# A change to a kernel

A Trainium2 kernel in Tile. Each change is traced through the code before it is run; then its result is given, and at the end why.

## The inputs

From the reference program:

~~~python
D_MODEL = 2048
BATCH = 1
SEQ = 256
DEPTH = 2
GRID_W = 64
CTX_LEN = 256
EPS = 1e-6
NA_HEADS = 8
NA_HEAD_DIM = 128
WIN_R = 8
WIN_C = 16
MLA_HEADS = 8
MLA_Q_RANK = 512
MLA_KV_RANK = 512
MLA_NOPE_DIM = 128
MLA_ROPE_DIM = 64
MLA_V_DIM = 128
MLA_SCALE = (MLA_NOPE_DIM + MLA_ROPE_DIM) ** -0.5
Q_BLOCK = 128
ROPE_BASE = 10000.0
DN_QK_HEADS = 16
DN_V_HEADS = 32
DN_K_DIM = 128
DN_V_DIM = 128
CONV_K = 5
CHUNK = 64
NA_WIDTH = NA_HEADS * NA_HEAD_DIM
MLA_WIDTH = MLA_HEADS * MLA_V_DIM
AB_MIX_WIDTH = NA_WIDTH + MLA_WIDTH
AB_SPLITS = (NA_WIDTH, NA_WIDTH, NA_WIDTH, MLA_Q_RANK, MLA_KV_RANK, MLA_ROPE_DIM, AB_MIX_WIDTH)
AB_IN_WIDTH = sum(AB_SPLITS)
DN_QK_WIDTH = DN_QK_HEADS * DN_K_DIM
DN_MIX_WIDTH = DN_V_HEADS * DN_V_DIM
DN_CONV_WIDTH = 2 * DN_QK_WIDTH + DN_MIX_WIDTH
DN_SPLITS = (DN_CONV_WIDTH, DN_MIX_WIDTH, 2 * DN_V_HEADS, 2 * DN_V_HEADS)
DN_IN_WIDTH = sum(DN_SPLITS)
F32 = jnp.float32
kernel_name = 'hybrid_na_mla_gdn_prefix_trunk'
def setup_inputs(seed: int = 0) -> dict:
    key = jax.random.key(seed)
    ks = iter(jax.random.split(key, 32))
    nrm = lambda shape, scale: jax.random.normal(next(ks), shape, F32) * scale
    ne, no = (DEPTH + 1) // 2, DEPTH // 2
    d = D_MODEL
    dt = jnp.exp(jax.random.uniform(next(ks), (no, 2, DN_V_HEADS), F32, minval=float(np.log(1e-3)), maxval=float(np.log(1e-1))))
    return {
        'x': nrm((BATCH, SEQ, d), 1.0),
        'c': nrm((BATCH, d), 1.0),
        'ctx': nrm((BATCH, CTX_LEN, d), 1.0),
        'c_ctx': nrm((d,), 1.0),
        'ab_w_mod': nrm((ne, d, 3 * d), d ** -0.5),
        'ab_b_mod': nrm((ne, 3 * d), 0.02),
        'ab_norm': 1.0 + nrm((ne, d), 0.1),
        'ab_w_in': nrm((ne, d, AB_IN_WIDTH), d ** -0.5),
        'ab_rpb': nrm((ne, NA_HEADS, 2 * WIN_R - 1, 2 * WIN_C - 1), 0.5),
        'ab_q_norm': 1.0 + nrm((ne, MLA_Q_RANK), 0.1),
        'ab_w_qb': nrm((ne, MLA_Q_RANK, MLA_HEADS * (MLA_NOPE_DIM + MLA_ROPE_DIM)), MLA_Q_RANK ** -0.5),
        'ab_kv_norm': 1.0 + nrm((ne, MLA_KV_RANK), 0.1),
        'ab_w_kvb': nrm((ne, MLA_KV_RANK, MLA_HEADS * (MLA_NOPE_DIM + MLA_V_DIM)), MLA_KV_RANK ** -0.5),
        'ab_w_out': nrm((ne, AB_MIX_WIDTH, d), AB_MIX_WIDTH ** -0.5),
        'dn_w_mod': nrm((no, d, 3 * d), d ** -0.5),
        'dn_b_mod': nrm((no, 3 * d), 0.02),
        'dn_norm': 1.0 + nrm((no, d), 0.1),
        'dn_w_in': nrm((no, d, DN_IN_WIDTH), d ** -0.5),
        'dn_conv': nrm((no, CONV_K, DN_CONV_WIDTH), CONV_K ** -0.5),
        'dn_a_log': jnp.log(jax.random.uniform(next(ks), (no, 2, DN_V_HEADS), F32, minval=1.0, maxval=16.0)),
        'dn_dt_bias': dt + jnp.log(-jnp.expm1(-dt)),
        'dn_o_norm': 1.0 + nrm((no, DN_V_DIM), 0.1),
        'dn_w_out': nrm((no, DN_MIX_WIDTH, d), DN_MIX_WIDTH ** -0.5),
        'final_norm': 1.0 + nrm((d,), 0.1),
    }
def setup_inputs(seed=0):
    import zlib
    import numpy as np
    out = dict(_drawn_inputs(seed))
    spreads = {}
    factors = {'ab_b_mod': 3.918,
     'ab_q_norm': 8.0,
     'ab_kv_norm': 4.017,
     'ab_rpb': 3.858,
     'dn_b_mod': 4.105}
    for name, (base, spread) in spreads.items():
        noise = np.random.default_rng([zlib.crc32(name.encode()), seed]).standard_normal(out[name].shape)
        drawn = base * np.exp(spread * noise) if base else spread * noise
        out[name] = __import__('jax').numpy.asarray(drawn.astype(out[name].dtype))
    for name, factor in factors.items():
        out[name] = (out[name] * factor).astype(out[name].dtype)
    return out
~~~

## The kernel

This version passes the check below. Parts that the changes do not touch are left out, as marked.

~~~python
import math
from contextlib import ExitStack, nullcontext
import concourse.bass as bass
import concourse.tile as tile
from concourse import mybir
from concourse._compat import with_exitstack
F32 = mybir.dt.float32
F32R = mybir.dt.float32r
AF = mybir.ActivationFunctionType
ALU = mybir.AluOpType
AX = mybir.AxisListType
PSUM = bass.MemoryType.PSUM
D = 2048
KT = 16
S = 256
T = 512
EPS = 1e-6
NA_SCALE = 128 ** -0.5
MLA_SCALE = 192 ** -0.5
NEG = -1.0e30
@with_exitstack
def trunk_kernel(ctx: ExitStack, tc: tile.TileContext, g):
    nc = tc.nc
    V, A, PE, P = nc.vector, nc.scalar, nc.tensor, nc.gpsimd
    const = ctx.enter_context(tc.tile_pool(name="const", bufs=1))
    wp = ctx.enter_context(tc.tile_pool(name="wp", bufs=2))
    big = ctx.enter_context(tc.tile_pool(name="big", bufs=1))
    dram = ctx.enter_context(tc.tile_pool(name="dram", bufs=1, space=bass.MemoryType.DRAM))
    mmp = ctx.enter_context(tc.tile_pool(name="mmp", bufs=2, space=PSUM))
    def mm_tile():
        return mmp.tile([128, T], F32, name="mm", tag="mm")
    def scratch(name, shape):
        return dram.tile(shape, F32, name=name, tag=name)
    def cst(name, shape, src=None):
        t = const.tile(shape, F32, name=name, tag=name)
        if src is not None:
            nc.scalar.dma_start(t, src)
        return t
    cc = cst("cc", [128, KT, 2], g["cond"])
    ident = cst("ident", [128, 128], g["ident"])
    ones = cst("ones", [128, 128])
    V.memset(ones, 1.0)
    half = cst("half", [128, 4])
    V.memset(half, -0.5)
    root = cst("root", [128, 4])
    V.memset(root, 0.5)
    epsv = cst("epsv", [128, 4])
    V.memset(epsv, EPS)
    vecs = cst("vecs", [128, 16 * 3 + 8 + 48 * 2 + 1], g["vecs"])
    ab_gain, dn_gain, f_gain = vecs[:, 0:16], vecs[:, 16:32], vecs[:, 32:48]
    q_gain, kv_gain = vecs[:, 48:52], vecs[:, 52:56]
    ab_bmod, dn_bmod = vecs[:, 56:104], vecs[:, 104:152]
    o_gain = vecs[:, 152:153]
    mods = [cst(f"mod{l}", [128, 48, 2]) for l in range(2)]
    Am = [cst(f"Am{l}", [128, KT, 2]) for l in range(2)]
    def load_raw(src, n=1024):
        raw = wp.tile([128, 1024], F32, name="raw", tag="raw", bufs=4)
        nc.sync.dma_start(raw[:, :n], src)
        return raw
    def split(raw, m=1024):
        hi = wp.tile([128, 1024], F32R, name="whi", tag="whi", bufs=3)
        lo = wp.tile([128, 1024], F32R, name="wlo", tag="wlo", bufs=3)
        A.copy(hi[:, :m], raw[:, :m])
        V.tensor_tensor(lo[:, :m], raw[:, :m], hi[:, :m].bitcast(F32), op=ALU.subtract)
        return hi, lo
    def load_split(src, n=2048):
        return [split(load_raw(src[:, c:min(n, c + 1024)], min(1024, n - c)), min(1024, n - c))
                for c in range(0, n, 1024)]
    def dense(ps, w, off, kt, xh, xl, k0=0, sl=slice(0, T), first=True, last=True):
        for k in range(kt):
            c = off + k * 128
            wh, wl = w[c // 1024]
            c = slice(c % 1024, c % 1024 + 128)
            PE.matmul(ps, wh[:, c], xh[:, k0 + k, sl], start=first and k == 0, stop=False)
            PE.matmul(ps, wh[:, c], xl[:, k0 + k, sl], start=False, stop=False)
            end = PE.matmul(ps, wl[:, c], xh[:, k0 + k, sl], start=False, stop=last and k == kt - 1)
        return end.ins
    def dense2(ps, w, off, kt, x, k0=0, first=True, last=True):
        p2 = ps.rearrange("p (c s) -> p c s", c=2)
        for k in range(kt):
            c = off + k * 128
            wh, wl = w[c // 1024]
            c = slice(c % 1024, c % 1024 + 128)
            start, stop = first and k == 0, last and k == kt - 1
            if stop:
                PE.matmul(p2[:, 0], wl[:, c], x[:, 0, k0 + k], start=False, stop=False)
            PE.matmul(p2, wh[:, c], x[:, :, k0 + k], start=start, stop=stop)
            if not stop:
                PE.matmul(p2[:, 0], wl[:, c], x[:, 0, k0 + k], start=False, stop=False)
    def sliced(wsrc, units, k0, n, xh, xl, pst, first, last):
        m = 128 * n
        raw = wp.tile([128, 1024], F32, name="raw", tag="raw", bufs=4)
        for e in range(2):
            nc.sync.dma_start(raw[:, m * e:m * e + m], wsrc[units[e]][:, 128 * k0:128 * k0 + m])
        w = split(raw, 2 * m)
        for e in range(2):
            dense(pst[e], [w], m * e, n, xh, xl, k0=k0, first=first, last=last)
    mod_loads = []
    def adaln(l, ps, pm, tp, order, bufs=3, after=None):
        wm, bmod, gain = ((g["ab_wm"], ab_bmod, ab_gain), (g["dn_wm"], dn_bmod, dn_gain))[l]
        for f0, n in order:
            ch, m = f0 // 4, 128 * n
            pmod = ps.tile([128, 512], F32, name="pmod", tag=pm[0], bufs=1)
            for kg in range(4):
# ... lines 105 to 107 left out
                if half == 0:
                    raw = [tp.tile([128, 1024], F32, name="mraw", tag="mraw", bufs=bufs) for _ in range(4 * m // w)]
# ... lines 110 to 121 left out
            acc = tp.tile([128, 512], F32, name="macc", tag="mraw", bufs=bufs)
            V.tensor_copy(acc[:, :m], pmod[:, :m])
            pt = ps.tile([128, 4, 128], F32, name="pmt", tag=pm[1], bufs=1)
# ... lines 125 to 135 left out
    def adaln_lanes(l, ps, pm, tp, chunks, after=None):
        wm, bmod, gain = ((g["ab_wm"], ab_bmod, ab_gain), (g["dn_wm"], dn_bmod, dn_gain))[l]
        for ch in chunks:
            acc = tp.tile([128, 2, 512], F32, name="lacc", tag="lacc", bufs=1)
            for kg in range(4):
                for i in range(2):
                    raw = tp.tile([128, 2, 512], F32, name="mraw", tag="mraw", bufs=3)
                    with tc.issue_after(after) if after else nullcontext():
                        nc.sync.dma_start(raw, wm[ch, kg].rearrange("p (q c) -> p q c", q=4)[:, 2 * i:2 * i + 2])
                    for q in range(2):
                        k = 4 * kg + 2 * i + q
                        for s in range(2):
                            if k == 0:
                                V.tensor_scalar(acc[:, s], raw[:, q], cond[:, k, s:s + 1], None, op0=ALU.mult)
                            else:
                                V.scalar_tensor_tensor(acc[:, s], raw[:, q], cond[:, k, s:s + 1], acc[:, s],
                                                       op0=ALU.mult, op1=ALU.add)
                    if i == 0 or kg < 3:
                        yield
            pt = ps.tile([128, 4, 2], F32, name="pml", tag=pm, bufs=1)
            for j in range(4):
                for s in range(2):
                    PE.matmul(pt[:, j, s:s + 1], acc[:, s, j * 128:j * 128 + 128], ones[:, 0:1], start=True, stop=True)
            f = slice(4 * ch, 4 * ch + 4)
            md = mods[l][:, f]
            V.tensor_tensor(md, pt, bmod[:, f].unsqueeze(2).broadcast_to([128, 4, 2]), op=ALU.add)
            if 4 <= ch < 8:
                f = slice(4 * ch - 16, 4 * ch - 12)
                V.tensor_scalar(Am[l][:, f], md, 1.0, None, op0=ALU.add)
                V.tensor_tensor(Am[l][:, f], Am[l][:, f], gain[:, f].unsqueeze(2).broadcast_to([128, 4, 2]), op=ALU.mult)
            yield
    def steps(it, n=1000):
        for _ in range(n):
            if next(it, it) is it:
                break
    def rstd_bcast(squares, nb, dim, ps, tag, tp, sq_tag="sq"):
        ss = ps.tile([128, 4], F32, name="ss", tag=tag, bufs=1)
        for tb in range(nb):
            for i, t in enumerate(squares[tb]):
                PE.matmul(ss[:, tb:tb + 1], t, ones[:, 0:1], start=i == 0, stop=i == len(squares[tb]) - 1)
        ms = tp.tile([128, 4], F32, name="ms", tag="ms")
        V.tensor_scalar(ms[:, :nb], ss[:, :nb], 1.0 / dim, EPS, op0=ALU.mult, op1=ALU.add)
        rs = tp.tile([128, 4], F32, name="rs", tag="rs")
        P.tensor_tensor(rs[:, :nb], ms[:, :nb], half[:, :nb], op=ALU.pow)
        dg = tp.tile([128, 4, 128], F32, name="dg", tag=sq_tag)
        rb = ps.tile([128, 512], F32, name="rb", tag=tag, bufs=1)
        for tb in range(nb):
            V.tensor_scalar(dg[:, tb], ident, rs[:, tb:tb + 1], None, op0=ALU.mult)
            PE.matmul(rb[:, tb * 128:(tb + 1) * 128], ones, dg[:, tb], start=True, stop=True)
        return rb
    def blocks_of(*tiles, n=T):
        return [[t[:, c:c + 128] for t in tiles] for c in range(0, n, 128)]
    def add_squares(acc, srcs, first, tp, n=T, sq_tag="sq", last=False):
        sq = acc if first else tp.tile([128, T], F32, name="sq", tag=sq_tag)
        m = n // len(srcs)
        for i, x in enumerate(srcs):
            A.activation(sq[:, i * m:(i + 1) * m], x, AF.Square)
        if not first and not last:
            V.tensor_tensor(acc[:, :n], acc[:, :n], sq[:, :n], op=ALU.add)
        return sq
    def modulate(l, src, rb, hh, hl, tp, ks=range(KT)):
        for k in ks:
            h = tp.tile([128, T], F32, name="mh", tag="mh", bufs=3)
# ... lines 199 to 210 left out
    def parts_tile(name):
        return big.tile([128, 2, KT, T], F32R, name=name, tag="hx")
    hx = parts_tile("hx")
    hh, hl = hx[:, 0], hx[:, 1]
    x1d = scratch("x1d", [128, KT, S])
    wab = g["ab_w"]
    abx = tc.alloc_tile_pool(name="abx", bufs=1)
    cond = abx.tile([128, KT, 32], F32, name="cond", tag="cond")
    xA = abx.tile([128, KT, S], F32, name="xA", tag="xA")
    xB = abx.tile([128, KT, S], F32, name="xB", tag="xB")
    NS, NP, MB = 16, 4, 7
    TR = 2
    with tc.tile_pool(name="s0", bufs=2) as tp, tc.tile_pool(name="s0p", bufs=1, space=PSUM) as ps:
        V.memset(cond, 0.0)
        A.activation(cond[:, :, 0:2], cc, AF.Silu)
        xs = ((xA, g["xT"]), (xB, g["cT"]))
        for j in range(0, KT, 4):
            for x, src in xs:
                nc.sync.dma_start(x[:, j:j + 4], src[:, j:j + 4])
        xq = tp.tile([128, 6, 4, S], F32, name="xq", tag="zs", bufs=1)
        sums = [xq[:, 0], xq[:, 1]]
        for j in range(0, KT, 4):
            for i, (x, _) in enumerate(xs):
                sq = xq[:, i if j == 0 else 2 + (j // 2 + i) % 4]
                A.activation(sq, x[:, j:j + 4], AF.Square)
                if j > 0:
                    V.tensor_tensor(sums[i], sums[i], sq, op=ALU.add)
        for t in sums:
            V.tensor_tensor(t[:, 0:2], t[:, 0:2], t[:, 2:4], op=ALU.add)
            V.tensor_tensor(t[:, 0], t[:, 0], t[:, 1], op=ALU.add)
        rb = rstd_bcast([b for t in sums for b in blocks_of(t[:, 0], n=S)], 4, D, ps, "pz3", tp)
        rbs = tp.tile([128, T], F32, name="rbs", tag="rbs", bufs=1)
        V.tensor_copy(rbs, rb)
        pz = [ps.tile([128, T], F32, name=f"pz{i}", tag=f"pz{i}") for i in range(NP)]
        zs = tp.tile([128, NS - NP, T], F32, name="zs", tag="zs", bufs=1)
        GROUPS = [(0, 1), (1, 1), (2, 2),(4,2),(6,2), (8, 4), (12, 4)]
        def mods_of(j):
            k0, n = GROUPS[j]
            return adaln(0, ps, ("pmod", "aux"), tp, [(k0, n), (16 + k0, n)], bufs=MB)
        def modulate_of(j, r=rbs):
            k0, n = GROUPS[j]
            modulate(0, lambda k, s: (xA, xB)[s][:, k], r, hh, hl, tp, range(k0, k0 + n))
# ... lines 253 to 270 left out
        go = [abx.tile([128, KT, S], F32, name="goA", tag="xA"), abx.tile([128, KT, S], F32, name="goB", tag="xB")]
# ... lines 272 to 275 left out
    with tc.tile_pool(name="ab", bufs=2, reuse_waits="tile") as tp, \
            tc.tile_pool(name="abp", bufs=2, space=PSUM, reuse_waits="tile") as ps:
        u, last_mm = NS, None
        mr = tc.alloc_tile_pool(name="mr", bufs=2)
        def later(pool, parts, after=None):
            for l, chunks, lanes in parts:
                if lanes:
                    yield from adaln_lanes(l, ps, "pm", pool, chunks, after)
                else:
                    yield from adaln(l, ps, ("pm", "pm"), pool, [(4 * ch, 4) for ch in chunks], after=after)
        ahead, pace = later(mr, ((0, range(8, 12), 1), (1, (0, 1), 1))), 1
        def unit(xh, xl, src=None):
            nonlocal u, last_mm
            if src is None:
                src = wab[u]
                u += 1
            p = mm_tile()
            for c in range(0, 2048, 1024):
                last_mm = dense(p, load_split(src[:, c:c + 1024], 1024), 0, 8, xh, xl, k0=c // 128, first=c == 0, last=c > 0)
                steps(ahead, pace)
            return p
# ... lines 297 to 300 left out
        def parts(src, name, n=T, scale=1.0, pool=None, bufs=1):
            t = (pool or tp).tile([128, 2, n], F32R, name=name, tag=name, bufs=bufs)
            both(t[:, 0], t[:, 1], src, scale)
            return t
        def both(hi, lo, src, scale=1.0):
            if scale == 1.0:
                A.copy(hi, src)
                V.tensor_tensor(lo, src, hi.bitcast(F32), op=ALU.subtract)
            else:
                A.mul(hi, src, scale)
                V.scalar_tensor_tensor(lo, src, scale, hi.bitcast(F32), op0=ALU.mult, op1=ALU.subtract)
        def product(ps, a, b, first, last):
            for i, (x, y) in enumerate(((0, 0), (0, 1), (1, 0))):
                PE.matmul(ps, a(x), b(y), start=first and i == 0, stop=last and i == 2)
        def attend(qT, kT, vT, h, bias=None, rope=None):
            pv = ps.tile([128, 4, 128], F32, name="pv", tag="tr", bufs=TR)
            for b in range(4):
                PE.transpose(pv[:, b], vT[:, b * 128:(b + 1) * 128], ident)
            vt = parts(pv.rearrange("p b d -> p (b d)"), "vt")
            po = ps.tile([128, T], F32, name="po", tag="st", bufs=1)
            for s in range(2):
                nk = 4 if s == 0 else 2
                c0 = 0 if s == 0 else S
                N = nk * 128
                PT = tp.tile([128, 2, 4, S], F32R, name="PT", tag="PT", bufs=1)
                for qb in range(2):
                    q0 = s * S + qb * 128
                    sp = ps.tile([128, T], F32, name="sp", tag="sp")
                    product(sp[:, :N], lambda i: qT[:, i, q0:q0 + 128], lambda i: kT[:, i, c0:T], True, rope is None)
                    if rope is not None:
                        qr, kr = rope
                        product(sp[:, :N], lambda i: qr[i][:, q0:q0 + 128], lambda i: kr[i][:, c0:T], False, True)
                    if s == 0 and bias is not None:
                        V.tensor_tensor(sp[:, :S], sp[:, :S], bias[:, qb], op=ALU.add)
                    mx = tp.tile([128, 1], F32, name="mx", tag="mx")
                    V.tensor_reduce(mx, sp[:, :N], axis=AX.X, op=ALU.max, negate=True)
                    pr = tp.tile([128, T], F32, name="pr", tag="pr")
                    sm = tp.tile([128, 1], F32, name="sm", tag="sm")
                    A.activation(pr[:, :N], sp[:, :N], AF.Exp, bias=mx, accum_out=sm)
                    rc = tp.tile([128, 1], F32, name="rc", tag="rc")
                    V.reciprocal(rc, sm)
                    V.tensor_scalar(pr[:, :N], pr[:, :N], rc, None, op0=ALU.mult)
                    pt = ps.tile([128, 4, 128], F32, name="pt", tag="tr", bufs=TR)
                    for b in range(nk):
                        PE.transpose(pt[:, b], pr[:, b * 128:(b + 1) * 128], ident)
                    qs = slice(qb * 128, (qb + 1) * 128)
                    both(PT[:, 0, :nk, qs], PT[:, 1, :nk, qs], pt[:, :nk])
                for b in range(nk):
                    c = (b if s == 0 else 2 + b) * 128
                    product(po[:, s * S:(s + 1) * S], lambda i: vt[:, i, c:c + 128], lambda i: PT[:, i, b],
                            b == 0, b == nk - 1)
                V.tensor_tensor(go[s][:, h], po[:, s * S:(s + 1) * S], go[s][:, h], op=ALU.mult)
        def keep(p, name):
            t = tp.tile([128, T], F32, name=name, tag=name, bufs=1)
            A.copy(t, p)
            return t
        def na_head(h):
            bias = tp.tile([128, 2, S], F32, name="bias", tag="bias")
            nc.sync.dma_start(bias, g["rpb"][h])
            qT = parts(unit(hh, hl), "qT", scale=NA_SCALE)
            kT = parts(unit(hh, hl), "kT")
            vT = keep(unit(hh, hl), "vT")
            return qT, kT, vT, h, bias
# ... lines 364 to 368 left out
        cr = tc.alloc_tile_pool(name="cr", bufs=1, reuse_waits="tile")
        craw = cr.tile([128, 8, T], F32, name="craw", tag="craw")
        rbl = []
        rbl2 = tp.tile([128, 2, T], F32, name="rbl", tag="vt", bufs=1)
# ... lines 373 to 381 left out
        rt = tp.tile([128, 2 * S + 128], F32, name="ropet", tag="ropet", bufs=1)
        nc.scalar.dma_start(rt, g["ropet"])
        cosT, sinT, perm = rt[:, :S], rt[:, S:2 * S], rt[:, 2 * S:]
        def roped(p, scale, parts_of):
            out = tp.tile([128, T], F32, name="rope", tag="rope", bufs=1)
# ... lines 387 to 390 left out
            pp = ps.tile([128, S], F32, name="pp", tag="tr", bufs=TR)
            PE.matmul(pp, perm, out[:, :S], start=True, stop=True)
            t = tp.tile([128, S], F32, name="rtmp", tag="mtmp")
            V.tensor_tensor(t, pp, sinT, op=ALU.mult)
            V.tensor_tensor(out[:, :S], out[:, :S], cosT, op=ALU.mult)
            V.tensor_tensor(out[:, :S], out[:, :S], t, op=ALU.add)
            for r, hi, lo in parts_of:
                both(hi, lo, out[r])
        kr = tp.tile([128, 2, T], F32R, name="kr", tag="kr", bufs=1)
        roped(krp, 1.0, [(slice(0, 128), kr[:, 0], kr[:, 1])])
        na7 = na_head(7)
        cx = parts_tile("cx")
        ch, qr = cx[:, 0], cx[:, 1]
        for i, gain in enumerate((q_gain, kv_gain)):
            for k in range(4):
                j = 4 * i + k
                V.scalar_tensor_tensor(craw[:, j], craw[:, j], gain[:, k:k + 1], rbl[i], op0=ALU.mult, op1=ALU.mult)
                A.copy(ch[:, j], craw[:, j])
                V.tensor_tensor(ch[:, 8 + j], craw[:, j], ch[:, j].bitcast(F32), op=ALU.subtract)
        cr.release()
        mr = tc.alloc_tile_pool(name="mr2", bufs=2, reuse_waits="tile")
        ahead = later(mr, ((1, (2, 3, 8), 0),))
        rows = slice(0, 64), slice(64, 128)
        attend(*na7)
        w = load_split(g["ab_wqr"])
        for j in range(4):
            p = mm_tile()
            dense(p, w, j * 512, 4, ch, ch[:, 8:])
            for e in range(2):
                A.activation(qr[rows[1 - e], 4 * j + 2 * e:4 * j + 2 * e + 2],
                             ones[rows[1 - e], 0:1].unsqueeze(2).broadcast_to([64, 2, T]), AF.Copy, scale=0.0)
            roped(p, MLA_SCALE, [(rows[e], *[qr[rows[e], 4 * j + 2 * e + i] for i in range(2)]) for e in range(2)])
        for h in range(8):
            w = load_split(g["ab_wb"][h], 1536)
            o = []
            for j, (k0, name, sc) in enumerate(((0, "qT", MLA_SCALE), (4, "kT", 1.0), (4, "vT", 1.0))):
                p = mm_tile()
                last_mm = dense(p, w, j * 512, 4, ch, ch[:, 8:], k0)
                o.append(keep(p, name) if name == "vT" else parts(p, name, scale=sc))
            steps(ahead, 1)
            attend(*o, 8 + h, None, ([qr[:, 2 * h + i] for i in range(2)], [kr[:, i] for i in range(2)]))
        steps(ahead)
        steps(later(mr, ((1, (9,), 0),), last_mm))
        pace = 0
        gx = parts_tile("gx")
        gh, gl = gx[:, 0], gx[:, 1]
        for k in range(KT):
            for s in range(2):
                sl = slice(s * S, (s + 1) * S)
                A.copy(gh[:, k, sl], go[s][:, k])
                V.tensor_tensor(gl[:, k, sl], go[s][:, k], gh[:, k, sl].bitcast(F32), op=ALU.subtract)
        x1 = [abx.tile([128, KT, S], F32, name="x1A", tag="xA"), abx.tile([128, KT, S], F32, name="x1B", tag="xB")]
        qacc = tp.tile([128, T], F32, name="qacc", tag="rope", bufs=1)
        for j in range(KT):
            xr = tp.tile([128, T], F32, name="xr", tag="pr")
# ... lines 446 to 448 left out
            if j == 0:
                ahead, pace = later(mr, ((1, (4, 5, 6, 7), 1),), last_mm), 1
            for s in range(2):
                sl = slice(s * S, (s + 1) * S)
# ... lines 453 to 458 left out
        ahead = later(mr, ((1, (10, 11), 0),), last_mm)
# ... lines 460 to 466 left out
    dnp = ctx.enter_context(tc.tile_pool(name="dnp", bufs=1, reuse_waits="tile"))
    def dcst(name, shape, src=None):
        t = dnp.tile(shape, F32, name=name, tag=name)
        if src is not None:
            nc.sync.dma_start(t, src)
        return t
    side = dnp.tile([128, 3, 64], F32R, name="side", tag="side")
    idr = dnp.tile([128, 128], F32R, name="idr", tag="idr")
# ... lines 475 to 479 left out
    DW = g["dn_w"]
    U_BA, U_K, U_Q, U_Z, U_V = 0, 1, 17, 33, 65
# ... lines 482 to 487 left out
    def dunit(u, sl):
        w = load_split(DW[u])
        p = mm_tile()
        n = sl.stop - sl.start
        dense(p[:, :n], w, 0, KT, hh, hl, sl=sl)
        return p[:, :n]
    turn = {}
    def alt(name, shape):
        turn[name] = 1 - turn.get(name, 1)
        return vp.tile(shape, F32, name=name, tag=f"{name}{turn[name]}", bufs=1)
    def conv_begin(p, ch, out, x):
        x = x[:, :p.shape[-1]]
        A.copy(x, p)
        A.activation(out, p, AF.Copy, scale=taps[:, ch, 2:3])
        return x
    def conv_taps(x, ch, out, which):
        p3 = x.rearrange("p (s t) -> p s t", t=S)
        o3 = out.rearrange("p (s t) -> p s t", t=S)
        for t in which:
            d = t - 2
            i0, i1 = max(0, -d), S - max(0, d)
            V.scalar_tensor_tensor(o3[:, :, i0:i1], p3[:, :, i0 + d:i1 + d], taps[:, ch, t:t + 1], o3[:, :, i0:i1],
                                   op0=ALU.mult, op1=ALU.add)
    def pair(t):
        return slice(0, 4, 3) if t == 0 else slice(1, 3)
    def tile_act(dst, src, func, halves):
        for st in range(dst.shape[-1] // 128):
            d, c = dst[:, st * 128:(st + 1) * 128], src[:, st // 2 * S:st // 2 * S + S]
            if halves:
                A.activation(d.rearrange("p (b h i) -> p b h i", b=2, h=2),
                             c.rearrange("p (c b i) -> p b c i", c=4, b=2)[:, :, pair(st % 2)], func)
            else:
                A.activation(d.rearrange("p (h i) -> p h i", h=2),
                             c.rearrange("p (c i) -> p c i", c=4)[:, pair(st % 2)], func)
    def by_pair(dst, src):
        A.copy(dst.rearrange("p s (h b i) -> p s b h i", h=2, b=2), src.rearrange("p s (b h i) -> p s b h i", b=2, h=2))
    def by_chunk(dst, src):
        for b in range(2):
            for h in range(2):
                nc.sync.dma_start(dst[64 * h + 32 * b:64 * h + 32 * b + 32], src[quad(b, h)])
    def quad(b, h):
        q = 2 * b + h
        return slice(32 * q, 32 * q + 32)
    FULL, XS = slice(0, T), slice(0, S)
    vp = ctx.enter_context(tc.tile_pool(name="vp", bufs=2, reuse_waits="tile"))
    def conv_silu(u, sl, ch, halves):
        return conv_of(dunit(u, sl), ch, halves)
    def conv_of(p, ch, halves):
        n = p.shape[-1]
        acc = vp.tile([128, T], F32, name="acc", tag="acc")[:, :n]
        conv_taps(conv_begin(p, ch, acc, alt("cin", [128, T])), ch, acc, (1, 3, 0, 4))
        ac2 = alt("ac2", [128, T])[:, :n]
        tile_act(ac2, acc, AF.Silu, halves)
        return ac2
    v_of, x_of, xp_of = {}, {}, {}
    def project(u, p):
        for i in range(p.shape[-1] // 128):
            x = x_of[u].rearrange("p (c i) -> p c i", c=4)[:, pair(i % 2)]
            V.scalar_tensor_tensor(x, p[:, i * 128:i * 128 + 128].rearrange("p (h i) -> p h i", h=2),
                                   mods[1][:, 32 + u, 0:1], x, op0=ALU.mult, op1=ALU.add)
    with tc.tile_pool(name="dn", bufs=2, reuse_waits="tile") as tp, \
            tc.tile_pool(name="dnps", bufs=2, space=PSUM, reuse_waits="tile") as ps:
        gst = tp.tile([128, 2, 16, 4, 2], F32, name="gst", tag="QKm", bufs=1)
        km = tp.tile([128, 1024], F32, name="km", tag="kq0", bufs=1)
        bst = km[:, 0:256].rearrange("p (u a k s h) -> p u a k s h", u=8, a=2, k=2, s=4)
        kinv, knorm = [km[:, c:c + 64].rearrange("p (k s) -> p k s", s=4) for c in (256, 320)]
        vnorm = tp.tile([128, 16, 4], F32, name="vnorm", tag="vnorm", bufs=1)
        qeps = tp.tile([128, 16, 2], F32, name="qeps", tag="qeps", bufs=1)
        cons = tp.tile([128, 1792], F32, name="cons", tag="sp", bufs=1)[:, :1600]
        nc.sync.dma_start(cons, g["dnc"])
        ch = cons[:, 0:768].rearrange("p (a n) -> p a n", a=6)
# ... lines 559 to 562 left out
        bg = vp.tile([128, T], F32, name="bg", tag="acc")
        t1 = vp.tile([128, T], F32, name="t1", tag="acc")
        t2 = tp.tile([128, T], F32, name="t2", tag="rhs")
        nea = tp.tile([128, 1], F32, name="nea", tag="nea", bufs=1)
        hi = slice(64, 128)
        A.activation(bg[:64], p[:64], AF.Sigmoid)
        A.activation(t1[hi], p[hi], AF.Identity, bias=ad[hi, 1:2])
        A.activation(t2[hi], t1[hi], AF.Abs)
        A.activation(t2[hi], t2[hi], AF.Exp, scale=-1.0)
        A.activation(t2[hi], t2[hi], AF.Ln, bias=1.0)
        V.scalar_tensor_tensor(t1[hi], t1[hi], 0.0, t2[hi], op0=ALU.max, op1=ALU.add)
        A.activation(nea[hi], ad[hi, 0:1], AF.Exp)
        V.tensor_scalar(bg[hi], t1[hi], nea[hi], -1.0, op0=ALU.mult, op1=ALU.mult)
        pb = ps.tile([128, 4, 128], F32, name="pb", tag="ks")
        bgp = alt("ac2", [128, T])
        tile_act(bgp, bg, AF.Copy, True)
        for st in range(4):
# ... lines 580 to 586 left out
        pgt = ps.tile([128, 2, 128], F32, name="pgt", tag="ks")
        for d in range(2):
            PE.matmul(pgt[:, d], gfl[:, d], cum[:, d], start=True, stop=True)
        gts = tp.tile([128, 2, 2, 128], F32R, name="gts", tag="X", bufs=1)
        gcol = [tp.tile([128, 8, 64], F32R, name=f"gcol{d}", tag="rhs") for d in range(2)]
        grow = [tp.tile([128, 2, 128], F32R, name=f"grow{d}", tag=f"ghl{d}", bufs=1) for d in range(2)]
# ... lines 593 to 599 left out
        def load_sums(kh):
            for d in range(2):
                src = sums[d][8 * kh:8 * kh + 8]
                for h in range(2):
                    nc.sync.dma_start(grow[d][32:48, kh % 2].bitcast(F32).rearrange("r (b h i) -> r h b i", b=2, h=2)[:, h],
                                      src.rearrange("u (x h b i) -> (u x) h b i", x=2, h=2, b=2)[:, h])
                nc.sync.dma_start(gcol[d][0:4].bitcast(F32), src.rearrange("u (r i) -> r u i", r=4))
        for d in range(2):
            pg = ps.tile([128, 4, 128], F32, name="pg", tag="ks")
# ... lines 609 to 618 left out
        def head(kh):
            sg, k2 = kh // 2, kh % 2
            nrm = tp.tile([128, 4], F32, name="nrm", tag="nrm")
# ... lines 622 to 626 left out
            pt = ps.tile([128, 4, 128], F32, name="ptk", tag="ks")
            for st in range(4):
                PE.transpose(pt[:, st], ack[:, st * 128:(st + 1) * 128], ident)
            junk = tp.tile([128, 128], F32, name="junk", tag="qtok", bufs=1)
# ... lines 631 to 636 left out
            ss = ps.tile([128, 2], F32, name="qss", tag="tr", bufs=1)
# ... lines 638 to 640 left out
            sp = tp.tile([128, 1792], F32, name="sp", tag="sp", bufs=1)
            kq = sp[:, 0:768].rearrange("p (s t) -> p s t", s=6)
            ktok = sp[:, 768:1280].rearrange("p (s t) -> p s t", s=4)
            AT = sp[:, 1280:1792].rearrange("p (a t h i) -> p a t h i", a=2, t=2, h=2)
# ... lines 645 to 652 left out
            for d, c, n in ((0, 0, 4), (1, 2, 4), (1, 1, 2)):
                pd = ps.tile([128, 512], F32, name="pd", tag="xu")[:, :128 * n].rearrange("p (u i) -> p u i", i=64)
                PE.matmul(pd, idr, side[:, c].unsqueeze(1).broadcast_to([128, 2 * n, 64]), start=True, stop=False)
                PE.matmul(pd, grow[d][:, kh % 2], gcol[d][:, :2 * n], start=False, stop=True)
                DTs.append(tp.tile([128, n, 2, 64], F32, name="DT", tag="DT") if n == 4 else
                           tp.tile([128, n, 2, 64], F32, name="DTo", tag="DTo", bufs=1))
                A.activation(DTs[-1].rearrange("p s h i -> p (s h) i"), pd, AF.Exp, scale=-1.0 if c == 2 else 1.0)
            yield
            if k2 == 0:
                NTs[sg] = tp.tile([128, 2, 2, 4, 2, 64], F32, name="NT", tag=f"NT{sg % 3}", bufs=1)
            kk = ps.tile([128, 4, 128], F32, name="kk", tag="kk", bufs=1)
# ... lines 664 to 679 left out
        def inverse(sg):
            NTu = NTs[sg].rearrange("p a k s h i -> p (a k s h) i")
            U = tp.tile([128, 2, 32, 64], F32, name="U", tag="U", bufs=1)
            X = tp.tile([128, 32, 32], F32, name="X", tag="X", bufs=1)
            L = tp.tile([128, 32, 32], F32, name="L", tag="L", bufs=1)
# ... lines 685 to 691 left out
            bt = tp.tile([128, 2, 8, 2], F32, name="bt", tag="bt", bufs=1)
# ... lines 693 to 695 left out
            bv = tp.tile([128, 32], F32, name="bv", tag="bv", bufs=1)
# ... lines 697 to 699 left out
            for k in range(31):
                rows, cols = slice(k + 1, 32), slice(0, k + 1)
                n, m = 31 - k, k + 1
                o = tp.tile([128, 16 * 16], F32, name="outer", tag="outer")[:, :n * m].rearrange("p (n m) -> p n m", n=n)
# ... lines 704 to 713 left out
            def left(d):
                px = ps.tile([128, 16, 32], F32, name="px", tag="xu")
                for u in range(16):
                    for h in range(2):
                        r1, r2 = quad(0, h), quad(1, h)
                        PE.matmul(px[r2, u], NTu[r1, 16 * d + u, hi], U[r1, 1, 16 * d + u, lo], start=True, stop=True,
                                  tile_position=(r1.start, r2.start))
                Xs = tp.tile([128, 16, 32], F32, name="Xs", tag="Xs")
                A.mul(Xs[64:128], px[64:128], -1.0)
                return Xs
# ... lines 724 to 727 left out
            pu = [ps.tile([128, 16, 32], F32, name="pu", tag="xu") for _ in range(2)]
# ... lines 729 to 746 left out
        ZH = 13
        def zunits(kh):
            zt = tp.tile([128, 2, S], F32, name="zt", tag="zt", bufs=1)
            for j in range(2):
                tile_act(zt[:, j], dunit(U_Z + 2 * kh + j, XS), AF.Silu, False)
                yield
            nc.sync.dma_start(spz[kh], zt)
        def mix(main, filler, n):
            for i, _ in enumerate(main):
                if i % n == n - 1:
                    next(filler, None)
        def chain(*parts):
            for p in parts:
                yield from p
# ... lines 761 to 774 left out
        def v_tiles(kh):
            if kh < 3:
                room[kh] = V_AT(kh)
            vx = room[kh % 3]
            vc = tp.tile([128, 512], F32, name="vc", tag="rhs")
            v_of[kh] = [t.rearrange("p (t e v) -> p t e v", t=2, e=2) for t in (vx, vc)]
            return v_of[kh]
        def v_store(kh, j, pv):
            for st, t in enumerate(v_of[kh]):
                for i in range(2):
                    A.activation(t[:, i, j], pv[:, 2 * st + i], AF.Copy, scale=vnorm[:, kh, 2 * st + i:2 * st + i + 1])
        def values(kh):
            v_tiles(kh)
            for j in range(2):
                ac2 = conv_silu(U_V + 2 * kh + j, FULL, 32 + 2 * kh + j, False)
                pv = ps.tile([128, 4, 128], F32, name="pvv", tag="tr", bufs=1)
                for st in range(4):
                    PE.transpose(pv[:, st], ac2[:, st * 128:(st + 1) * 128], ident)
                v_store(kh, j, pv)
                yield
        def V_AT(k):
            if k == 2:
                return tp.tile([128, 512], F32, name="vx2", tag="zt", bufs=1)
            if k == 0:
                room["a"] = tp.tile([128, 2048], F32, name="ra", tag="NT2", bufs=1)
            return room["a"][:, 512 * k:512 * k + 512]
        room = {}
# ... lines 802 to 820 left out
        FS = [(0, 0), (1, 0), (1, 1), (0, 1)]
        class Head:
            pass
        def cut(t, i, shape):
            n = math.prod(shape)
            v = t[:, i * n:i * n + n]
            return v.rearrange("p (a b c) -> p a b c", a=shape[0], b=shape[1]) if len(shape) == 3 else \
                v.rearrange("p (a b) -> p a b", a=shape[0])
        def pair_of(at, shape):
            return [cut(room[t], i, shape) for t, i in at]
        for n, tag, size in (("b", "NT0", 2048), ("c", "NT1", 2048), ("e", "U", 4096), ("f", "sp", 1792), ("g", "kq0", 1024),
                             ("h", "DTo", 256)):
            room[n] = tp.tile([128, size], F32, name="r" + n, tag=tag, bufs=1)
        B, Q = [2, 4, 128], [2, 2, 128]
# ... lines 835 to 838 left out
        kq = [pair_of((("g", 0), ("g", 1)), [4, 128]),
              [tp.tile([128, 2, 128], F32, name="kq1", tag=t, bufs=1) for t in ("QKm", "qtok")]]
        kt = [pair_of((("f", 4), ("f", 5)), [2, 128]),
              [tp.tile([128, 2, 128], F32, name="kt1", tag=t, bufs=1) for t in ("ghl0", "ghl1")]]
# ... lines 843 to 845 left out
        Rs = vp.tile([128, T], F32, name="R", tag="cin1", bufs=1)
        Rs = [cut(Rs, i, [2, 128]) for i in range(2)]
        vh = vp.tile([128, T], F32R, name="vh", tag="ac21", bufs=1)
        vss = [[cut(vh, i, [2, 128]), tp.tile([128, 2, 128], F32R, name="vl", tag="outer")] for i in range(2)]
        tail_e = room["e"][:, 3072:].rearrange("p (a b) -> p a b", a=4)
        ksp = tp.tile([128, 2, 2, 2, 128], F32R, name="ksp", tag="X", bufs=1)
        vns = pair_of((("f", 6), ("h", 0)), [2, 128])
        def blocks(dst, src):
            nc.sync.dma_start(dst[0:64, :, :, 0:64], src[0:64])
            for a in range(2):
                nc.sync.dma_start(dst[64:128, a, :, 64:128], src[64:128, 1 - a])
        def load(kh, s):
            o = Head()
            o.s, o.kh = s, kh
            n = 4 if s == 0 else 2
            o.kq, o.kt = kq[s][kh % 2], kt[s][kh % 2]
            nc.sync.dma_start(o.kq, spk[kh][:, 512 * s:512 * s + 128 * n].rearrange("p (s t) -> p s t", t=128))
            nc.sync.dma_start(o.kt, spt[kh][:, 256 * s:256 * s + 256].rearrange("p (s t) -> p s t", t=128))
            u0 = (kh % 2) * 8 + s * 4
            o.ub = zb[s][kh % 2]
            blocks(o.ub, spu[kh // 2][:, :, u0:u0 + 4])
            if s == 0:
                o.ab = zb[2][kh % 2]
                blocks(o.ab, spt[kh][:, 512:1024].rearrange("p (a u i) -> p a u i", a=2, i=64))
                o.ot = ots[kh % 2]
            return o
        def split_keys(o):
            h, l = ksp[:, o.s, 0], ksp[:, o.s, 1]
            A.copy(h, o.kt)
            P.tensor_tensor(l, o.kt, h.bitcast(F32), op=ALU.subtract)
        def step(o, n):
# ... lines 877 to 881 left out
            R = o.v[:, t]
            if n == 0:
                split_keys(o)
            pks = ps.tile([128, 4, 128], F32, name="pks", tag=("xu", "kk")[s], bufs=2 - s)
            if not first:
# ... lines 887 to 891 left out
                R = Rs[s]
# ... lines 893 to 899 left out
            ptr = ps.tile([128, 4, 128], F32, name="ptr", tag="ks")
# ... lines 901 to 914 left out
            if not last:
                p0 = pks[:, 2:4] if s == 1 else ps.tile([128, 2, 128], F32, name="psu", tag="xu")
# ... lines 917 to 940 left out
        ngain = tp.tile([128, 1], F32, name="ngain", tag="ngain", bufs=1)
        V.tensor_scalar(ngain, o_gain, -1.0, None, op0=ALU.mult)
        def finish(o):
            ot = o.ot
            nrm = tp.tile([128, 4], F32, name="nrm", tag="nrm")
            rn = tp.tile([128, 4], F32, name="rn", tag="rn")
# ... lines 947 to 956 left out
            of = ot.rearrange("p t h v -> p (t h) v")
            V.tensor_tensor(of, of, rn.unsqueeze(2).broadcast_to([128, 4, 128]), op=ALU.mult)
            yield
            po = ps.tile([128, 2, 2, 128], F32, name="pot", tag="tr", bufs=1)
# ... lines 961 to 968 left out
        NE = 8
        W = [DW[u][:, c:c + 1024] for u in range(U_V + 2, U_V + 32) for c in (0, 1024)]
        NV = len(W)
        wo_order = [(u, c) for u in range(NE) for c in range(3)]
        W += [g["dn_wo"][u][:, 1024 * c:1024 * c + 1024] for u, c in wo_order]
        raws, wt = [], []
        def hi():
            j = len(wt)
            if j < len(W):
                while len(raws) < min(len(W), j + 3):
                    raws.append(load_raw(W[len(raws)]))
                h = wp.tile([128, 1024], F32R, name="whi", tag="whi", bufs=3)
                A.copy(h, raws[j])
                wt.append([h])
        def lo():
            j = len(wt) - 1
            if len(wt[j]) == 1:
                h = wt[j][0]
                w = wp.tile([128, 1024], F32R, name="wlo", tag="wlo", bufs=3)
                V.tensor_tensor(w, raws[j], h.bitcast(F32), op=ALU.subtract)
                wt[j].append(w)
        def tile_mm(p, j, k0, xh, xl, sl, first, last):
            for k in range(8):
                if sl is XS:
                    dense2(p, [tuple(wt[j])], 128 * k, 1, gx, k0=k0 + k, first=first and k == 0, last=last and k == 7)
                    yield
                    continue
                dense(p, [tuple(wt[j])], 128 * k, 1, xh, xl, k0=k0 + k, sl=sl, first=first and k == 0, last=last and k == 7)
                yield
        class Unit:
            pass
        def nothing():
            return iter(())
        vq = []
        def value_unit(q):
            o = Unit()
            o.kh, o.j = 1 + q // 2, q % 2
            o.ch = 32 + 2 * o.kh + o.j
            o.p = mm_tile()
            if o.j == 0:
                v_tiles(o.kh)
            return o
        def take(it, n):
            for _ in range(n):
                if next(it, it) is it:
                    return
# ... lines 1015 to 1017 left out
        def gate(k, n, go=None):
            if go is None:
                go = (tp.tile([128, 4, S], F32, name="gin", tag="L", bufs=1) if k // 4 % 2 else tail_e)[:, :n]
                nc.sync.dma_start(go, god[:, k:k + n])
            A.copy(gh[:, k:k + n], go)
            P.tensor_tensor(gl[:, k:k + n], go, gh[:, k:k + n].bitcast(F32), op=ALU.subtract)
        def residual(u, p):
            if u % 2 == 0:
                xo = vp.tile([128, 2, S], F32, name="xo", tag=("acc", "acc", "ac20", "cin0")[u // 2], bufs=(2, 2, 1, 1)[u // 2])
                nc.sync.dma_start(xo, x1d[:, u:u + 2])
                xp_of[u // 2] = xo
                for e in range(2):
                    x_of[u + e] = xo[:, e]
            project(u, p)
        def early():
            done = None
            for i, (u, c) in enumerate(wo_order):
                if c == 0:
                    p = mm_tile()
                for k, _ in enumerate(tile_mm(p, NV + i, 8 * c, gh, gl, XS, c == 0, c == 2)):
                    if done and k == 4:
                        residual(*done)
                        done = None
                    yield
                if c == 2:
                    done = u, p
            residual(*done)
        cs, xs, fins = {}, {}, {}
        cs[0] = load(0, 1)
        order = tc.manual_schedule(engines={mybir.EngineType.PE, mybir.EngineType.DVE, mybir.EngineType.Activation})
        order.__enter__()
# ... lines 1049 to 1051 left out
        GATES = {56: (0, 4, 8), 57: (12, 16), 58: (20,), 66: (24,)}
        LAG = 6
        fins = nothing()
        for st in range(-2, 64 + LAG):
            i, n = st // 4, st % 4
            j, m = (st - LAG) // 4, (st - LAG) % 4
            if n == 0 and i < 16:
                cs[i].v = v_of[i][1]
                cs[i].St = tp.tile([128, 2, 2, 128], F32, name="St", tag=("DT", "DT", "Xs")[i % 3])
                if i < 15:
                    cs[i + 1] = load(i + 1, 1)
            if m == 0:
                if -1 <= j < 15:
                    xs[j + 1] = load(j + 1, 0)
                    xs[j + 1].v, xs[j + 1].St = v_of[j + 1][0], cs[j + 1].St
                if j >= 0:
# ... lines 1068 to 1071 left out
            X = step(xs[j], m) if j >= 0 else nothing()
            C = step(cs[i], n) if 0 <= i < 16 else nothing()
# ... lines 1074 to 1082 left out
            if prev is not None and st % 2 == 0:
                acc = vp.tile([128, T], F32, name="acc", tag="acc")
                x = conv_begin(prev.p, prev.ch, acc, vp.tile([128, T], F32, name="cin", tag="cin0", bufs=1))
            elif prev is not None:
                ac2 = vp.tile([128, T], F32, name="ac2", tag="ac20", bufs=1)
# ... lines 1088 to 1102 left out
            if prev is not None and st % 2 == 1:
                pv = ps.tile([128, 4, 128], F32, name="pvv", tag="tr", bufs=1)
# ... lines 1105 to 1117 left out
            take(X, 1)
            if x is not None and prev is not None and st % 2 == 0:
                conv_taps(x, prev.ch, acc, (0, 4))
            if m == 2:
                take(fins, 1)
            if vals and st % 2 == 1:
                prev = cur
            for k in GATES.get(st, ()):
# ... lines 1126 to 1134 left out
        xo = tp.tile([128, KT - NE, S], F32, name="xr", tag="NT2", bufs=1)
        nc.sync.dma_start(xo, x1d[:, NE:])
        for u in range(NE, KT):
            x_of[u] = xo[:, u - NE]
            xp_of[u // 2] = xo[:, u // 2 * 2 - NE:u // 2 * 2 - NE + 2]
        qacc = tp.tile([128, T], F32, name="qacc", tag="DT")
        i = 0
        for u in [v for e in range(KT - NE) for v in (e, NE + e)]:
            k0 = 24 if u < NE else 0
            w = load_split(g["dn_wo"][u][:, 128 * k0:], 4096 - 128 * k0)
            p = mm_tile() if i % 2 else ps.tile([128, T], F32, name="mm2", tag="ks")
# ... lines 1146 to 1159 left out
def _layout(inputs):
# ... lines 1161 to 1163 left out
    def fm(a):
        return np.ascontiguousarray(a.T.reshape(-1, 128, a.shape[0]).transpose(1, 0, 2))
    def units(w, kt=None):
        K, C = w.shape
        return np.ascontiguousarray(w.reshape(K // 128, 128, C // 128, 128).transpose(2, 1, 0, 3)).reshape(C // 128, 128, K)
    def vec(v):
        return v.reshape(-1, 128).T
    r["xT"], r["cT"] = fm(f("x")[0]), fm(f("ctx")[0])
    cond = np.empty((128, KT, 2), np.float32)
# ... lines 1173 to 1238 left out
def _program(arrays):
    import concourse.bacc as _bacc
    import concourse.tile as _tile
    nc = _bacc.Bacc("TRN2", target_bir_lowering=False, num_devices=1)
    g = {n: nc.dram_tensor(n, a.shape, F32, kind="ExternalInput").ap() for n, a in arrays.items()}
    g["out"] = nc.dram_tensor("out", (128, KT, S), F32, kind="ExternalOutput").ap()
    with _tile.TileContext(nc, schedule_with_timeline_sim=True) as tc:
        trunk_kernel(tc, g)
    return nc
def kernel(**inputs):
    import numpy as np
    from concourse.bass_utils import run_bass_kernel_spmd as _run
    arrays = _layout(inputs)
    nc = _program(arrays)
    r = _run(nc, [arrays], core_ids=[0])
    o = np.asarray(r.results[0]["out"])
    return np.ascontiguousarray(o.transpose(2, 1, 0)).reshape(1, S, D)
~~~

## The check

Each version is built for the chip and then run in the instruction-level simulator with its race detector on. The run must end, and the outputs must be finite and agree with the reference within bounds. A version can fail by a data race, a semaphore race, a deadlock, NaN or inf, wrong values, a read of memory that it has not written, or a refusal by the build. The simulator fills memory that was never written with NaN and refuses most reads of bytes that still belong to an earlier tile. Tile gives a tile its slot at its first write; tiles of one tag take their slots in the order in which the code first writes them, while other ready work may be reordered; a deadlock over slots is found when the kernel is built. The race detector takes semaphore waits and drains, with what follows from them, as order. Queue order serves between TensorE's matmuls and transposes, except in the row-tile case below; on another engine it does not order a compute instruction's write after an earlier compute instruction's read, whatever the distance. It also counts as data races, when nothing orders them, two engines on one PSUM bank and 32-partition quadrant, reads included; two matmuls from different row tiles of one tiling mode into one bank and quadrant; and two Pool instructions in which different Q7 cores both read or both write the same 16 partitions, the cores being counted from each operand's start partition. A wait on an engine's compute instruction covers its earlier compute instructions. Most reads of SBUF or PSUM bytes last written under another tensor's name are refused, padding included.

## Change 1, to the kernel above

~~~diff
--- before.py
+++ after.py
@@ -52,6 +52,7 @@
     ab_bmod, dn_bmod = vecs[:, 56:104], vecs[:, 104:152]
     o_gain = vecs[:, 152:153]
     mods = [cst(f"mod{l}", [128, 48, 2]) for l in range(2)]
+    cond1 = cst("cond1", [128, KT, 1])
     Am = [cst(f"Am{l}", [128, KT, 2]) for l in range(2)]
     def load_raw(src, n=1024):
         raw = wp.tile([128, 1024], F32, name="raw", tag="raw", bufs=4)
@@ -164,6 +165,33 @@
                 V.tensor_scalar(Am[l][:, f], md, 1.0, None, op0=ALU.add)
                 V.tensor_tensor(Am[l][:, f], Am[l][:, f], gain[:, f].unsqueeze(2).broadcast_to([128, 4, 2]), op=ALU.mult)
             yield
+    def lanes(l, chunks, acc_of, cnd, n, pt_of):
+        wm, bmod = ((g["ab_wm"], ab_bmod), (g["dn_wm"], dn_bmod))[l]
+        tiles = [(ch, t) for ch in chunks for t in range(8)]
+        load = lambda ch, t: load_raw(wm[ch, t // 2][:, t % 2 * 1024:t % 2 * 1024 + 1024])
+        ahead = load(*tiles[0])
+        yield
+        for i, (ch, t) in enumerate(tiles):
+            raw, ahead = ahead, load(*tiles[i + 1]) if i + 1 < len(tiles) else None
+            if t == 0:
+                acc = acc_of(ch)
+            for q in range(2):
+                k = 2 * t + q
+                for e in range(n):
+                    x = raw[:, 512 * q:512 * q + 512]
+                    if k == 0:
+                        V.tensor_scalar(acc[e], x, cnd[:, k, e:e + 1], None, op0=ALU.mult)
+                    else:
+                        V.scalar_tensor_tensor(acc[e], x, cnd[:, k, e:e + 1], acc[e], op0=ALU.mult, op1=ALU.add)
+            yield
+            if t == 7:
+                pt = pt_of(n)
+                for j in range(4):
+                    for e in range(n):
+                        PE.matmul(pt[:, j, e:e + 1], acc[e][:, j * 128:j * 128 + 128], ones[:, 0:1], start=True, stop=True)
+                yield
+                f = slice(4 * ch, 4 * ch + 4)
+                V.tensor_tensor(mods[l][:, f, :n], pt, bmod[:, f].unsqueeze(2).broadcast_to([128, 4, n]), op=ALU.add)
     def steps(it, n=1000):
         for _ in range(n):
             if next(it, it) is it:
@@ -223,6 +251,7 @@
     with tc.tile_pool(name="s0", bufs=2) as tp, tc.tile_pool(name="s0p", bufs=1, space=PSUM) as ps:
         V.memset(cond, 0.0)
         A.activation(cond[:, :, 0:2], cc, AF.Silu)
+        A.copy(cond1, cond[:, :, 0:1])
         xs = ((xA, g["xT"]), (xB, g["cT"]))
         for j in range(0, KT, 4):
             for x, src in xs:
@@ -409,7 +438,7 @@
                 V.tensor_tensor(ch[:, 8 + j], craw[:, j], ch[:, j].bitcast(F32), op=ALU.subtract)
         cr.release()
         mr = tc.alloc_tile_pool(name="mr2", bufs=2, reuse_waits="tile")
-        ahead = later(mr, ((1, (2, 3, 8), 0),))
+        ahead = later(mr, ((1, (2, 3), 0),))
         rows = slice(0, 64), slice(64, 128)
         attend(*na7)
         w = load_split(g["ab_wqr"])
@@ -430,7 +459,6 @@
             steps(ahead, 1)
             attend(*o, 8 + h, None, ([qr[:, 2 * h + i] for i in range(2)], [kr[:, i] for i in range(2)]))
         steps(ahead)
-        steps(later(mr, ((1, (9,), 0),), last_mm))
         pace = 0
         gx = parts_tile("gx")
         gh, gl = gx[:, 0], gx[:, 1]
@@ -972,10 +1000,11 @@
         wo_order = [(u, c) for u in range(NE) for c in range(3)]
         W += [g["dn_wo"][u][:, 1024 * c:1024 * c + 1024] for u, c in wo_order]
         raws, wt = [], []
+        depth = 3
         def hi():
             j = len(wt)
             if j < len(W):
-                while len(raws) < min(len(W), j + 3):
+                while len(raws) < min(len(W), j + depth):
                     raws.append(load_raw(W[len(raws)]))
                 h = wp.tile([128, 1024], F32R, name="whi", tag="whi", bufs=3)
                 A.copy(h, raws[j])
@@ -1051,6 +1080,8 @@
         outs = early()
         GATES = {56: (0, 4, 8), 57: (12, 16), 58: (20,), 66: (24,)}
         LAG = 6
+        gates = lanes(1, (8, 9), lambda ch: [room["e"][:, 3072 + 512 * (ch % 2):3584 + 512 * (ch % 2)]], cond1, 1,
+                      lambda n: ps.tile([128, 4, n], F32, name="pml", tag="tr", bufs=1))
         fins = nothing()
         for st in range(-2, 64 + LAG):
             i, n = st // 4, st % 4
@@ -1122,6 +1153,10 @@
                 take(fins, 1)
             if vals and st % 2 == 1:
                 prev = cur
+            if st == 3:
+                depth = 2
+            if 4 <= st < 56:
+                depth = 2 if next(gates, 0) is None else 3
             for k in GATES.get(st, ()):
                 gate(k, 4)
             if st == 68:
~~~

### Trace

1. The diff, in order.
 - `cond1 = cst("cond1", [128, KT, 1])`: a new const tile, 16 fp32 or 64 bytes per partition.
 - `lanes(...)`: a new generator. It loads `raw` tiles (wp, 4 slots), accumulates on DVE, makes column matmuls into `pt_of(n)`, and writes `mods[l][:, f, :n]`.
 - `A.copy(cond1, cond[:, :, 0:1])` in pool s0.
 - `later(mr, ((1, (2, 3), 0),))` loses chunk 8, and the separate call for chunk 9 is removed.
 - `hi()` prefetches to `j + depth` instead of `j + 3`.
 - `gates = lanes(1, (8, 9), ...)`: accumulators in `room["e"]` columns 3072 to 4095, PSUM tile `pml` in tag "tr" with `bufs=1`.
 - In the scan loop: `depth = 2` at st 3, then one `next(gates, 0)` per st from 4 to 55.

2. `cond1`. `cond[:, :, 0:2]` is written by the Silu activation before `A.copy` reads it. Both sides have shape [128, 16, 1]. The const tile lives to the end, while `cond` in abx does not. `lanes` reads `cnd[:, k, e:e+1]` with e = 0 only, a [128, 1] pointer scalar. This closes at the write in s0.

3. Coverage of `mods[1]`. Chunks 8 and 9 give f = 32..39. The printed reader is `project`, with `mods[1][:, 32 + u, 0:1]`, and only column 0 is now written. `early()` handles u in 0..7, exactly those features. Features u = 8..15 come from `later(mr, ((1, (10, 11), 0),), last_mm)`, which is kept. The scale chunks 4..7 also stay. Column 1 of features 32..39 has no printed reader.

4. Arithmetic of the new lanes. Tile (ch, t) loads `wm[ch, t // 2]`, columns `t % 2 * 1024`, which is k = 2t and 2t+1. `adaln_lanes` reads kg and i with k = 4kg + 2i + q, so t = 2kg + i and the layouts agree. k = 0 initialises the accumulator and k = 15 ends it. `pt` [128, 4, 1] matches `mods[l][:, f, :1]` and the broadcast bias. Each matmul has an fp32 [128, 128] stationary operand and a one-column moving operand, and its output is in PSUM, so it is legal. Each is a single matmul with start=True. The Trainium skill's PSUM page says that first_mm clears bits and not data, so the four columns keep their values.

5. Accumulator bytes. `room["e"]` is [128, 4096]. Chunk 8 takes 3072:3584 and chunk 9 takes 3584:4096, the area of `tail_e`. The printed uses of `tail_e` are in `gate`, from st 56 on. Other assignments to `room["e"]` are in left-out lines 835 to 838 and 843 to 845. A three-block use of B = [2, 4, 128] would end at 3072. Nothing printed shows an overlap, and tile dependencies would order accesses to the one tile `re`.

6. Raw slots. Do four slots suffice? At depth 2, `raws` holds W[j] and W[j+1], and the gates hold the current tile and `ahead`: four. At st 4 the prefetch left by depth 3 already covers j + 2, so `hi()` catches up first. A gate load is traced before the reads of the current raw, but it needs a fifth slot only if W[j-1] is still unread. Its `lo()` comes before the following `hi()`, since `lo` uses `len(wt) - 1`. The exact places of `hi` and `lo` are in the left-out woven lines, so only the count is settled here.

7. Trips of `gates`.
 - st 4: loads tile 0, then yields.
 - st 5: tile i = 0. st 6: i = 1. st 12: i = 7, the yield after the accumulation.
 - st 13: `pt = pt_of(n)` and four matmuls, then a yield.
 - st 14: `V.tensor_tensor(mods...)` reads `pt`, then tile i = 8.
 - st 21: i = 15.
 - st 22: the second `pml` and its matmuls, then a yield.
 - st 23: `V.tensor_tensor` reads `pml`, and the generator ends. `next` gives 0 and depth returns to 3.
 It finishes well before st 56, when the gates of `early` begin.

8. Can `pml` stay held across one st in tag "tr" with one slot? The other user in the loop is `if prev is not None and st % 2 == 1: pv = ps.tile(... name="pvv", tag="tr", bufs=1)`. `finish` also has `pot` in that tag.
 - First chunk: `pml` is written at the end of st 13, after that st's `pvv`. It is read at the end of st 14, an even st with no `pvv`. This trip is clear of `pvv`.
 - Second chunk: the two chunks are 9 sts apart, so the parity flips. `pml` is written at the end of st 22. At st 23 the code reaches `pvv` first, in the middle of the body, while the reader of `pml` stands at the bottom of the body. `prev` is set at every odd st while values remain. With 30 value units at two sts each, the loop has units left at st 23.

9. Could the scheduler lift the reader over the `pvv` transposes? `tc.manual_schedule` lists PE, DVE and Activation, so these three keep code order. The single slot frees only after DVE runs the `mods` addition. PE cannot pass the first `pvv` transpose, which needs that slot. DVE must first run everything traced before the addition in st 23. After the `pvv` block stands `take(X, 1)`, with X = `step(xs[4], 1)`. In `step` the printed `pks`, `ptr` and `psu` tiles are PE products feeding the recurrence. Lines 1105 to 1117 are left out, so the exact DVE instruction that needs later PE work is unseen. A cycle follows if any such DVE result depends on PE work after `pvv`: PE waits for the slot, the slot waits for DVE's addition, and DVE waits for PE. Weight work adds another edge: `lo()` writes `wlo` slots that are freed by PE matmuls.

10. `pot` against the first chunk. Between the ends of st 13 and st 14, m goes from 3 to 0, and the printed `take(fins, 1)` is at m == 2. Lines 1068 to 1071 at m == 0 are left out, so whether `pot` falls there is not visible. It is not needed for the finding of step 9.

11. The removed blocks. The chunk 8 and 9 traces carried no printed wait beyond their own tile dependencies. `steps(ahead)` still drains chunks 2 and 3. `last_mm` is assigned later by its other users.

12. Weighing. Values, indices, operands and the raw-slot count hold. The second `pml` occupies the only "tr" slot across an odd st whose `pvv` comes before its reader, with three engines in fixed order. That slot cycle should be met when the kernel is built. The remaining doubt is the left-out part of the loop body, since a pass would need no DVE dependence on PE after `pvv` in st 23. The forecast is a deadlock.

Verdict before the run: it deadlocks (chance of passing: 14 in 100).

### Result

The version deadlocked.

~~~text
DeadlockException: Deadlock detected!
Tile xr_23635 (needed by I-23636, InstDMACopy from kernel.py::1171) is waiting for a slot of tag 'NT2' of pool 'dn' (bufs=1); all of that tag's slots are held by ra_16467.
Tile pvv_19095 (needed by I-19096, InstMatmult from kernel.py::1137) is waiting for a slot of tag 'tr' of pool 'dnps' (bufs=1); all of that tag's slots are held by pml_19042.
Tile raw_19368 (needed by I-19369, InstDMACopy from kernel.py::59) is waiting for a slot of tag 'raw' (without tag= or offset=, a tile's tag is its name) of pool 'wp' (bufs=4); all of that tag's slots are held by raw_19066, raw_19167, raw_19169, raw_19266.
If the tiles on a line above must be live at the same time, raise bufs= for their tag or give some of them another tag.
  line 1287, in kernel: nc = _program(arrays)
  line 1280, in _program: with _tile.TileContext(nc, schedule_with_timeline_sim=True) as tc:
~~~

## Trying a fix

Steps 8 and 9 found this: `pml_19042` is the second chunk's tile, held in the one "tr" slot from st 22, so `pvv_19095` cannot start at st 23. The raw and NT2 lines likely follow from it. The repair must put the `mods` addition in the trip that writes `pml`.

~~~diff
--- before.py
+++ after.py
@@ -190,5 +190,4 @@
                     for e in range(n):
                         PE.matmul(pt[:, j, e:e + 1], acc[e][:, j * 128:j * 128 + 128], ones[:, 0:1], start=True, stop=True)
-                yield
                 f = slice(4 * ch, 4 * ch + 4)
                 V.tensor_tensor(mods[l][:, f, :n], pt, bmod[:, f].unsqueeze(2).broadcast_to([128, 4, n]), op=ALU.add)
~~~

Each `pml` is now written and read at the bottom of one trip, st 13 and st 21, after that trip's `pvv` and before the next one. Tile 8 moves to st 13 and the generator ends at st 21. The raw count stays at two W tiles plus two gate tiles. What remains is unseen: a `pvv` or `pot` reader in a left-out line placed after `pml`, a reader of the unwritten column 1, or a `room["e"]` overlap. Chance of passing: 83 in 100.

The patched version passed the check.

The run confirms that holding the second chunk's `pml` across the `pvv` of st 23 was the fault, and that no separate raw or NT2 fault stood behind it. The repair did not have to put the addition in the trip that writes `pml`: it was enough to put it before the next tile of tag "tr" in code order, and the message also names another tag or more `bufs=`. It does not name the DVE instruction that closed the cycle, and the patched version was not run on a chip. The patch cures the fault for the check and keeps the whole change. It gives up the one-st gap between matmuls and addition, so DVE meets the addition in the same trip. No other printed place needs it.

## Why change 1 failed

By the check's text, the tiles of a tag are first written in the order in which the code writes them. With one slot, the next tile must also wait for the last reader of the tile before it. Under `tc.manual_schedule` that reader cannot move ahead on DVE. Before the change, chunks 8 and 9 ran in `adaln` with tag "pm" in pool `abp`, before `dnps` opened, so no tile of theirs met `pvv`.

On a chip. The build stops while the instructions are being ordered, so no program exists and nothing reaches a chip.

The trace in hindsight. The forecast of a deadlock was right, with the cause reached. Steps 7 and 8 decided it, and their trip counts hold when recounted.

Step 9 left the closing DVE dependence conditional on unseen lines of `step` and the loop. The result settles that a cycle exists, but does not name that instruction. Step 6 settled only the count of four raw slots. The patched version keeps the same `depth` logic and passes, so the raw wait was not an independent fault. Steps 5 and 10 rested partly on left-out lines. The patched version leaves the accumulator columns of step 5 in place, but it no longer holds `pml` from st 13 to st 14, so it does not test step 10.

To carry over. When a generator with a PSUM tile in a single-slot tag is mixed into a manually ordered loop, count the trips and check that no `yield` parts the tile's matmuls from its last reader across another tile of that tag. Do this for every chunk, since an odd distance between chunks changes which st parity holds the slot.
